# A change to a kernel

A Trainium2 kernel in raw Bass. Each change is traced through the code before it is run; then its result is given, and at the end why.

## The inputs

From the reference program:

~~~python
D_MODEL = 1024
BATCH = 1
SEQ = 1024
DEPTH = 1
DEC_BATCH = 1
DEC_SEQ = 64
PAST_LEN = 512
CHUNK = 64
D_MIX = D_MODEL
D_CONV = D_MIX // 4
D_ATT = D_MIX // 2
D_SC = D_MIX - D_CONV - D_ATT
N_HEADS_B = 8
HEAD_DIM_B = D_ATT // N_HEADS_B
CONV_A_WIDTH = 31
CONV_C_WIDTH = 3
BAND_CHUNKS = 8
BAND_PAST = BAND_CHUNKS * CHUNK
REL_CLIP = 128
N_REL = 2 * REL_CLIP + 1
N_MEM = 256
N_HEADS_X = 4
HEAD_DIM_X = D_MODEL // N_HEADS_X
D_FF = 4 * D_MODEL
EPS = 1e-6
NEG = -1e30
IN_COLS = 2 * D_CONV + 3 * D_ATT + 3 * D_SC
SPLITS = (D_CONV, 2 * D_CONV, 2 * D_CONV + D_ATT, 2 * D_CONV + 2 * D_ATT, 2 * D_CONV + 3 * D_ATT,
          2 * D_CONV + 3 * D_ATT + D_SC, 2 * D_CONV + 3 * D_ATT + 2 * D_SC)
kernel_name = 'hybrid_streaming_encoder_step'
~~~

## The kernel

This version passes the check below. Parts that the changes do not touch are left out, as marked.

~~~python
from contextlib import ExitStack
import numpy as np
import concourse.bass as bass
from concourse import mybir
F32 = mybir.dt.float32
F32R = mybir.dt.float32r
ACT = mybir.ActivationFunctionType
ALU = mybir.AluOpType
AX = mybir.AxisListType
P = 128
D = 1024
KT = D // P
# ... lines 13 to 15 left out
T = NCH * CH
# ... lines 17 to 33 left out
S_MEM, S_IN, S_OUT, S_XQ, S_XO, S_UP = 0, 16, 38, 46, 54, 62
# ... lines 35 to 42 left out
class Semaphores:
    def __init__(self, sem):
# ... lines 45 to 59 left out
        self.tile_done = sem("tile_done")
# ... lines 61 to 95 left out
        self.ya_done = sem("ya_done")
        self.gn_done = sem("gn_done")
        self.qk_sq = sem("qk_sq")
        self.qk_stat = sem("qk_stat")
        self.qk_root = sem("qk_root")
        self.qk_rc = sem("qk_rc")
        self.qk_nrm = sem("qk_nrm")
        self.bx_in = sem("bx_in")
        self.bx_done = sem("bx_done")
        self.ext_out = sem("ext_out")
        self.rep_out = sem("rep_out")
        self.bias_in = sem("bias_in")
        self.bias_ready = sem("bias_ready")
        self.cache_in = sem("cache_in")
        self.cache_out = sem("cache_out")
        self.kv_out = sem("kv_out")
        self.gq_ready = sem("gq_ready")
        self.rx_ready = sem("rx_ready")
        self.v_copy = sem("v_copy")
        self.s_done = sem("s_done")
        self.ttr_done = sem("ttr_done")
        self.exp_done = sem("exp_done")
        self.rec_done = sem("rec_done")
        self.o_div = sem("o_div")
        self.t_done = sem("t_done")
        self.pt_act = sem("pt_act")
        self.pt_dve = sem("pt_dve")
        self.pv_done = sem("pv_done")
        self.o_used = sem("o_used")
        self.o_sq = sem("o_sq")
        self.o_sum = sem("o_sum")
        self.o_nrm = sem("o_nrm")
        self.b_hi = sem("b_hi")
        self.b_lo = sem("b_lo")
        self.x2_in = sem("x2_in")
        self.y1_out = sem("y1_out")
        self.xs_sq = sem("xs_sq")
        self.xkv_in0 = sem("xkv_in0")
        self.xkv_in1 = sem("xkv_in1")
        self.xkv_in2 = sem("xkv_in2")
        self.xkv_in3 = sem("xkv_in3")
        self.x_s = sem("x_s")
        self.x_min = sem("x_min")
        self.x_exp = sem("x_exp")
        self.x_rec = sem("x_rec")
# ... lines 141 to 146 stand in the diff
        self.o_pad = sem("o_pad")
        self.y1_in = sem("y1_in")
        self.y2_out = sem("y2_out")
        self.w_inx0 = sem("w_inx0")
        self.w_inx1 = sem("w_inx1")
        self.t_x = sem("t_x")
        self.t_f = sem("t_f")
        self.t_hi = sem("t_hi")
        self.t_lo = sem("t_lo")
        self.sp_sum = sem("sp_sum")
        self.sp_hi = sem("sp_hi")
        self.sp_lo = sem("sp_lo")
        self.prod = sem("prod")
        self.p_copy = sem("p_copy")
        self.u_add = sem("u_add")
        self.u_rel = sem("u_rel")
        self.u_sq = sem("u_sq")
        self.q_t = sem("q_t")
        self.b11_out = sem("b11_out")
        self.b21_out = sem("b21_out")
        self.b22_out = sem("b22_out")
        self.t_out0 = sem("t_out0")
        self.t_out12 = sem("t_out12")
        self.a11_in = sem("a11_in")
        self.a21_in = sem("a21_in")
        self.ws_in0 = sem("ws_in0")
        self.ws_in1 = sem("ws_in1")
        self.r_in = [sem(f"r_in{i}") for i in range(8)]
        self.y2_back = sem("y2_back")
        self.s1_done = sem("s1_done")
        self.d_sum = sem("d_sum")
        self.d_whi = sem("d_whi")
        self.d_wlo = sem("d_wlo")
        self.d_rhi = sem("d_rhi")
        self.d_rlo = sem("d_rlo")
        self.d_pair = sem("d_pair")
        self.d_step = sem("d_step")
        self.d_read = sem("d_read")
        self.last_out = sem("last_out")
        self.stored = sem("stored")
class BandOperands:
    def __init__(self, V, KC, VC):
        self.V, self.KC, self.VC = V, KC, VC
def build(nc, xT, memT, slabs, wdn, params, rbrev, ctxa, ctxc, kcT, vc, mkcT, mvc,
          o_y, o_ca, o_cc, o_k, o_v, o_kc, o_vc, o_mk, o_mv):
    ctx = ExitStack()
    with ctx:
        base = (nc.sbuf_base + 31) // 32 * 32
        TB = 4 * T
        A0, B0, Y0, W0 = base, base + 16 * TB, base + 32 * TB, base + 40 * TB
        R0 = W0 + 3 * 8192
        def at(name, shape, dt, off):
            return nc.alloc_sbuf_tensor_at(name, shape, dt, offset=off, align_bytes=16)
        def sem(name):
            return ctx.enter_context(nc.semaphore(name))
        A = [at("A_hi", [P, KT * T], F32R, A0), at("A_lo", [P, KT * T], F32R, A0 + 8 * TB)]
        B = [at("B_hi", [P, KT * T], F32R, B0), at("B_lo", [P, KT * T], F32R, B0 + 8 * TB)]
        Y = at("Y", [P, KT * T], F32, Y0)
        RAW = at("w_raw", [P, 2, D], F32, W0)
        WH = at("w_hi", [P, 2, D], F32R, W0 + 8192)
        WL = at("w_lo", [P, 2, D], F32R, W0 + 16384)
        TT = at("square", [P, T], F32, R0)
        RSTD = at("rstd", [P, T], F32, R0 + TB)
        ACC = RSTD
        c0 = R0 + 2 * TB
# ... lines 212 to 220 left out
        GQ = at("gq_scaled", [P, 3], F32, c2 + 608)
        MIN = at("neg_max", [P, 6], F32, c2 + 640)
        SUM = at("exp_sum", [P, 6], F32, c2 + 672)
        REC = at("exp_rec", [P, 6], F32, c2 + 704)
        assert c2 + 736 <= nc.sbuf_usable_end
        MR = at("mem_raw", [P, 8, NMEM], F32, B0)
        MX = [at("mem_hi", [P, 8 * NMEM], F32R, B0 + 8192), at("mem_lo", [P, 8 * NMEM], F32R, B0 + 16384)]
        MSQ = at("mem_sq", [P, 8, NMEM], F32, B0 + 24576)
        KV = at("mem_kv", [P, 16, NMEM], F32, B0 + 32768)
        VMN = at("mem_v", [P, 2, D], F32, B0 + 49152)
        MSUM = at("mem_sum", [P, NMEM], F32, B0 + 57344)
        RM = at("mem_rstd", [P, NMEM], F32, B0 + 60416)
        RAWM = at("w_raw_mem", [P, 2, D], F32, B0 + 61440)
        def slot(name, i, dt=F32):
            return at(name, [P, T], dt, B0 + i * TB)
        UEW = CA + SEQ + CA + DEC
        UE = at("ua_ext", [P, 2, UEW], F32, B0)
        CAW = UEW - CA
        CAV = at("conv_acc", [P, 2, CAW], F32, B0 + 9216)
        QKV = [slot(f"q_raw{j}", (14, 8, 10, 12)[j]) for j in range(4)] \
            + [slot(f"k_raw{j}", (15, 9, 11, 13)[j]) for j in range(4)] \
            + [slot(f"v_raw{j}", 7 - j) for j in range(4)]
        BCC = slot("bc_c", 6)
        AT = []
        for r in range(2):
            o = A0 + 8 * r * TB
            AT.append(BandOperands(
                V=at(f"v{r}", [P, 9, P], F32, o + 4 * TB),
                KC=at(f"kc{r}", [P, 512], F32, o + 4 * TB + 9216),
                VC=at(f"vc{r}", [P, 4, P], F32, o + 4 * TB + 13312)))
        SS = [[at(f"scores{r}{h}", [P, 640], F32, B0 + o) for h, o in enumerate(offs)]
              for r, offs in enumerate(((9488, 12048), (14608, 0)))]
        BIAS = [at("bias0", [P, 2, 640], F32, B0 + TB), at("bias1", [P, 2, 640], F32, W0 + 18432)]
        PT = [at(f"pt{r}", [P, 4, 256], F32, W0 + 5120 * r) for r in range(2)]
        PT5 = [at(f"pt5{r}", [P, 256], F32, W0 + 5120 * r + 4096) for r in range(2)]
        RX = at("rec_heads", [P, 9, 2, 64], F32, R0)
        ESUM = at("exp_sums", [P, 36, 2], F32, c2)
        EREC = at("exp_recs", [P, 36, 2], F32, c2 + 288)
        BX = at("bias_ext", [8, 768], F32, B0 + 5 * TB)
        ext_d = nc.dram_tensor("bias_ext_d", [8, 768], F32, kind="Internal").ap()
        rep_d = nc.dram_tensor("bias_rep_d", [P, 8 * 768], F32, kind="Internal").ap()
        y1_d = nc.dram_tensor("y1_d", [KT, P, T], F32, kind="Internal").ap()
        OS = [at(f"o_sq{i}", [P, T], F32, A0 + i * TB) for i in range(2)]
        RAW2 = at("w_raw_b", [P, 2, D], F32, A0 + 2 * TB)
        W2 = [at("w_hi_b", [P, 2, D], F32R, A0 + 2 * TB + 8192), at("w_lo_b", [P, 2, D], F32R, A0 + 2 * TB + 16384)]
# ... lines 266 to 272 stand in the diff
        TF = [at(f"t{i}_raw", [P, 4, HT], F32, B0 + (8 + 2 * i) * TB) for i in range(4)]
        TX = {i: at(f"x1{i}_scaled", [P, 4, HT], F32, B0 + 2 * i * TB) for i in (1, 3)}
        WQ = [at("wq_hi", [P, 4, 512], F32R, W0 + 8192), at("wq_lo", [P, 4, 512], F32R, W0 + 16384)]
        RAWX = at("w_raw_x", [P, 2, D], F32, Y0)
        SW = at("w_sum", [P, 4, 512], F32, Y0 + 8192)
        TMP = at("prod_tmp", [P, 3, HT], F32, Y0 + 16384)
        HST = at("hid_stage", [P, 2, SEQ + DEC], F32, Y0 + 22912)
        TQ = [at("quad_sum0", [P, HT], F32, R0), at("quad_sum1", [P, HT], F32, R0 + 2176),
              at("quad_sum2", [P, HT], F32, Y0 + 31616)]
        U = HT + 2
        ZA11 = [at(f"a11_{z}", [P, 4, U], F32, B0 + o * TB) for z, o in enumerate((2, 10, 4, 12))]
        ZA21 = [at(f"a21_{z}", [P, 4, U], F32, o) for z, o in
                enumerate((B0 + 6 * TB, B0 + 14 * TB, A0 + 4 * TB, A0 + 6 * TB))]
        ZS = [at(f"s2_{z}", [P, 4, w], F32, o) for z, (w, o) in
              enumerate(((U, A0 + 12 * TB), (U, A0 + 14 * TB), (T, A0), (T, A0 + 8 * TB)))]
        RR = [[at(f"r_{n}_a", [P, 4, T], dt, A0 + o * TB)[:, :, HT:2 * HT],
               at(f"r_{n}_b", [P, 4, U], dt, B0 + o * TB)[:, :, 0:HT]]
              for n, dt, o in (("hi", F32R, 0), ("lo", F32R, 8), ("raw", F32, 8))]
        rd = nc.dram_tensor("quads_d", [7, KD, P, HT], F32, kind="Internal").ap()
        y2_d = nc.dram_tensor("y2_d", [KT, P, T], F32, kind="Internal").ap()
        def y(i):
            return Y[:, i * T:(i + 1) * T]
        SGM = [y(4), y(5)]
        PS = ctx.enter_context(nc.psum_tensor("ps", [P, 8, 512], F32))
        s = Semaphores(sem)
        w_in = [s.w_in0, s.w_in1]
        w_in_mem = [s.w_in_mem0, s.w_in_mem1]
        w_inx = [s.w_inx0, s.w_inx1]
        ws_in = [s.ws_in0, s.ws_in1]
        mem_in = [s.mem_in0, s.mem_in1]
        xkv_in = [s.xkv_in0, s.xkv_in1, s.xkv_in2, s.xkv_in3]
        def par_col(name, i=0):
            return PAR[:, _cols[name] + i:_cols[name] + i + 1]
        def ps_tile(par):
            return PS[:, 3 * par:3 * par + 3, 0:CH]
        def chunks(ap):
            return ap.rearrange("p (c n) -> p c n", n=CH)
        def act_split(e, sl, par, tile_needed):
            e.wait_ge(w_in[par], sl * 8 + (16 - 8 * par - 8 * S_IN // 2))
            e.wait_ge(s.tile_done, tile_needed)
            e.activation(WH[:, par], RAW[:, par], ACT.Copy).then_inc(s.w_hi, 1)
        def dve_split(e, sl, par):
            e.wait_ge(s.w_hi, sl + 1)
            e.tensor_tensor(WL[:, par], RAW[:, par], WH[:, par].bitcast(F32), ALU.subtract).then_inc(s.w_lo, 1)
        def act_split_mem(e, i, q):
            e.wait_ge((w_in if q < 2 else w_in_mem)[q % 2], i * 16 + 16)
            e.wait_ge(s.tile_done, i * 4 + (q - 1))
            e.activation(WH[:, q % 2], (RAW if q < 2 else RAWM)[:, q % 2], ACT.Copy).then_inc(s.w_hi, 1)
        def dve_split_mem(e, i, q):
            e.wait_ge(s.w_hi, i * 4 + (q + 1))
            e.tensor_tensor(WL[:, q % 2], (RAW if q < 2 else RAWM)[:, q % 2], WH[:, q % 2].bitcast(F32), ALU.subtract)\
                .then_inc(s.w_lo, 1)
        def act_split2(e, sl, par):
            e.wait_ge(w_in[par], 8 * (sl - par) + 16 - 8 * S_IN // 2)
            e.activation(W2[0][:, par], RAW2[:, par], ACT.Copy).then_inc(s.w_hi, 1)
        def dve_split2(e, sl, par):
            e.wait_ge(s.w_hi, sl + 1)
            e.tensor_tensor(W2[1][:, par], RAW2[:, par], W2[0][:, par].bitcast(F32), ALU.subtract).then_inc(s.w_lo, 1)
        def pe_part(e, par, wpar, X, ks, W=None, k0=0, woff=0, first=True, last=True, kwait=None):
            wh, wl = W or (WH, WL)
            for n, k in enumerate(ks):
# ... lines 334 to 336 left out
                for m, (wt, xt) in enumerate(((wh, X[0]), (wh, X[1]), (wl, X[0]))):
# ... lines 338 to 341 left out
            if last:
                ins.then_inc(s.tile_done, 1)
# ... lines 344 to 360 left out
        def pe_stat(e, cnt, srcs, bc_seen, bank=6):
# ... lines 362 to 365 left out
            for n, src in enumerate(srcs):
# ... lines 367 to 381 left out
        def act_bcast(e, cnt, dst):
            for pp in range(2):
                e.wait_ge(s.bc_done, cnt.bc + 1)
                e.activation(two_quarters(dst, pp), ps_half(), ACT.Copy).then_inc(s.bc_used, 1)
# ... lines 386 to 398 left out
        def keys(n):
            b = n % 9
            tiles = min(b + 1, 5)
            cols = 576 if b == 8 else 128 * tiles
            return tiles, cols, 640 - cols
# ... lines 404 to 447 left out
        def score_cols(n, h):
            cols = keys(n)[1]
            c0 = 0 if h == 0 else 1024 - max(0, cols - 512)
            return PS[:, 0:3].rearrange("p a b -> p (a b)")[:, c0:c0 + cols], c0
# ... lines 452 to 455 left out
        def xblocks(u):
            return 1 if u % 5 == 4 else 2
        def xexps(u):
            return 9 * (u // 5) + 2 * (u % 5)
        def xcols(u):
            p = u % 5
            return slice(256 * (p % 2), 256 * (p % 2) + 256) if p < 4 else slice(0, P)
        def xgroup(u):
            return 3 * (u // 5) + (u % 5) // 2, u % 5 in (1, 3, 4)
# ... lines 465 to 501 left out
        def stream_load(e, m):
            ii = {first: i for i, (first, _) in STREAM.items()}[m // 8 * 8]
# ... lines 504 to 528 left out
        def _(sp):
# ... lines 530 to 557 left out
            def load_kv(h):
                for n, src in enumerate((o_mk[2 * h:2 * h + 2].rearrange("k p n -> p k n"),
# ... lines 560 to 562 left out
                    sp.dma_start(XKV[h][:, n].rearrange("p (k n) -> p k n", k=2), src).then_inc(xkv_in[h], 16)
# ... lines 564 to 566 left out
            sp.wait_ge(s.tile_done, S_XQ)
            for h in range(3):
                load_kv(h)
            with sp.Fori(S_XQ // 2 + 1, S_XO // 2) as i:
                load(i, RAW)
            sp.wait_ge(s.tile_done, S_XO)
            load_kv(3)
            load(S_XO // 2, RAW2)
            with sp.Fori(S_XO // 2 + 1, S_UP // 2 + 1) as i:
# ... lines 576 to 623 left out
        def _(g):
            for k in range(KT):
# ... lines 626 to 631 left out
                if k == 0:
# ... lines 633 to 638 left out
                    for n, (ap, value) in enumerate((
# ... lines 640 to 672 left out
            def load_bias(j):
# ... lines 674 to 678 left out
                else:
                    g.wait_ge(s.w_lo, S_OUT)
                    g.wait_ge(s.tile_done, S_OUT)
# ... lines 682 to 723 left out
            for m in range(KT):
                g.wait_ge(s.tile_read, S_XO + m + 1)
# ... lines 726 to 728 left out
            def quads(hp):
# ... lines 730 to 740 left out
                g.tensor_tensor(TQ[0][:, :], b12, b11, ALU.subtract).then_inc(s.q_t, 1)
                g.wait_ge(s.q_t, 4 * hp + 1)
                g.tensor_tensor(TQ[1][:, :], b22, TQ[0][:, :], ALU.subtract).then_inc(s.q_t, 1)
                g.tensor_tensor(TQ[2][:, :], b22, b12, ALU.subtract).then_inc(s.q_t, 1)
# ... lines 745 to 752 left out
                g.tensor_tensor(TQ[0][:, :], b21, TQ[1][:, :], ALU.subtract).then_inc(s.q_t, 1)
# ... lines 754 to 797 left out
        def _(e):
            cnt = Count()
            e.wait_ge(s.const_ready, 5)
            e.activation(STA[:, 0:1], EPSC[:, :], ACT.Copy)
            e.wait_ge(w_in[0], 16)
            e.activation(WH[:, 0, 0:512], RAW[:, 0, 0:512], ACT.Copy).then_inc(s.w0_hi, 1)
            e.wait_ge(s.params_in, 16)
            for half in range(2):
                e.wait_ge(mem_in[half], 16)
                for k in range(4 * half, 4 * half + 4):
                    e.activation(MX[0][:, k * NMEM:(k + 1) * NMEM], MR[:, k], ACT.Copy,
                                 scale=par_col("norm_mem", k)).then_inc(s.mem_hi, 1)
                    if k == 1:
                        e.activation(WH[:, 0, 512:1024], RAW[:, 0, 512:1024], ACT.Copy).then_inc(s.w_hi, 1)
                if half:
                    e.wait_ge(w_in[1], 16)
                    e.activation(WH[:, 1], RAW[:, 1], ACT.Copy).then_inc(s.w_hi, 1)
            e.activation(MSQ[:, :, :], MR[:, :, :], ACT.Square).then_inc(s.mem_sq, 1)
            def x_hi(k):
                e.wait_ge(s.x_in, k * 16 + 16)
                e.wait_ge(s.params_in, 16)
                e.activation(A[0][:, bass.ds(k * T, T)], Y[:, bass.ds(k * T, T)], ACT.Copy,
# ... lines 820 to 856 left out
            for n in range(4):
                e.wait_ge(s.mv_tr, n + 1)
                e.activation(VMN[:, n // 2, (n % 2) * 512:(n % 2) * 512 + 512], PS[:, 6 + n % 2, :], ACT.Copy)\
# ... lines 860 to 863 left out
            def group_sq(tiles, ready, dst):
                for h in range(2):
                    e.wait_ge(*ready[h])
                    e.activation(dst[h], tiles[h], ACT.Square).then_inc(s.g_sq, 1)
            def rec_heads(j, part):
# ... lines 869 to 874 left out
                e.activation(RX[:, b0:b1], EREC[:, 9 * j + b0:9 * j + b1].unsqueeze(3).to_broadcast([P, b1 - b0, 2, 64]),
                             ACT.Copy).then_inc(s.rx_ready, 1)
            for i in range(4, 22):
# ... lines 878 to 889 left out
                if i == 11:
                    for c in range(4):
                        e.wait_ge(s.bc_done, cnt.bc + 1)
                        e.activation(BCC[:, quarter(c)], PS[:, 7, 0:QT], ACT.Copy).then_inc(s.bc_used, 1)
                        cnt.bc += 1
                if i == 18:
# ... lines 896 to 900 left out
                    e.activation(STA[:, :], PS[:, 7, 0:QT], ACT.Copy, scale=1.0 / 256).then_inc(s.stat_read, 1)
# ... lines 902 to 921 left out
            def exps(n):
                _, cols, _ = keys(n)
                for h in range(2):
                    e.wait_ge(s.ttr_done, 2 * n + h + 1)
                    m = 2 * (n % 2) + h
                    e.activation(SS[n % 2][h][:, 0:cols], SS[n % 2][h][:, 0:cols], ACT.Exp, bias=MIN[:, m:m + 1],
                                 scale=-1.0, accum_out=ESUM[:, n, h:h + 1]).then_inc(s.exp_done, 1)
            def o_out(n):
# ... lines 930 to 932 left out
                e.activation(y(2 + j)[:, q0:q0 + w], PS[:, 7, c0_:c0_ + w], ACT.Copy).then_inc(s.o_used, 1)
            def pt_copy(n):
# ... lines 935 to 938 left out
                e.activation(pt_piece(n, 0), PS[0:rows, 4, 0:w], ACT.Copy).then_inc(s.pt_act, 1)
# ... lines 940 to 945 left out
            def b_hi(k):
# ... lines 947 to 952 left out
                e.activation(B[0][:, k * T:(k + 1) * T], y(k), ACT.Copy).then_inc(s.b_hi, 1)
# ... lines 954 to 988 left out
            def residual(t0, i, par, norm, acc0):
                m = i * 2 + par
                e.wait_ge(s.tile_read, m + (t0 + 1))
                e.wait_ge(s.acc_done, m + acc0)
                if not isinstance(i, int):
                    act_split(e, m + (t0 + 2), par, m + (t0 + 1))
                e.activation(A[0][:, bass.ds(m * T, T)], Y[:, bass.ds(m * T, T)], ACT.Copy,
                             scale=PAR[:, bass.ds(m + _cols[norm], 1)]).then_inc(s.a_hi, 1)
                e.activation(TT[:, :], Y[:, bass.ds(m * T, T)], ACT.Square).then_inc(s.sq_done, 1)
            for par in range(2):
                residual(S_OUT, 0, par, "norm_x", 8)
            with e.Fori(1, 4) as i:
                for par in range(2):
                    residual(S_OUT, i, par, "norm_x", 8)
            act_root(e, cnt, D)
            act_bcast(e, cnt, RSTD)
            def xexp(u):
                e.wait_ge(s.x_min, u + 1)
                if u >= 3:
                    e.wait_ge(s.x_t, u - 2)
                    e.wait_ge(s.x_rec, u - 2)
                for b in range(xblocks(u)):
                    m = 2 * (u % 3) + b
                    e.activation(XS[:, u % 3, b], PS[:, u % 3, b * NMEM:(b + 1) * NMEM], ACT.Exp, bias=MIN[:, m:m + 1],
                                 scale=-1.0, accum_out=SUM[:, m:m + 1]).then_inc(s.x_exp, 1)
            for i in range(8):
                if i < 6:
                    act_split(e, S_XQ + i + 2, i % 2, S_XQ + i + 1)
                h = i // 2
                if i == 7:
                    xexp(0)
                    xexp(1)
                    xexp(2)
                if i % 2:
                    for k in range(2):
                        e.wait_ge(s.tile_read, S_XQ + 2 * h + k + 1)
                        if h:
                            e.wait_ge(s.stat_done, cnt.stat)
                        e.activation(XSQ[k][:, :], y(2 * h + k), ACT.Square).then_inc(s.xs_sq, 1)
                if i % 2 == 0 and i:
                    act_root(e, cnt, 256)
                    cnt.bc += 2
            def xpt_copy(u):
                q, _ = xgroup(u)
                e.wait_ge(s.x_t, u + 1)
# ... lines 1034 to 1042 stand in the diff
                for d in range(2):
                    lo, c, w = (512 * g, 0, 512) if g < 2 else (SEQ, 64, 64)
# ... lines 1045 to 1053 stand in the diff
                    act_root(e, cnt, 256)
                    cnt.bc += 2
                if done is not None:
                    xo_hi(done)
                done = q if last else None
                if u in (12, 13):
                    act_split2(e, S_XO + u - 12, u - 12)
            xo_hi(done)
            e.wait_ge(s.x_pv, N_XQ)
            for par in range(2):
                act_split(e, S_XO + 2 + par, par, S_XO)
            for par in range(2):
                residual(S_XO, 0, par, "norm_ff", 16)
            with e.Fori(1, 4) as i:
                for par in range(2):
                    residual(S_XO, i, par, "norm_ff", 16)
            def quad_scaled(i):
                if i == 1:
                    e.wait_ge(s.tile_done, S_XO + 8)
                    e.wait_ge(s.tile_read, S_XO + 8)
                lo = 0 if i == 1 else HT
                for k in range(4):
                    e.activation(TX[i][:, k], y(k)[:, lo:lo + HT], ACT.Copy, scale=par_col("norm_ff", k)).then_inc(s.t_x, 1)
            def t_hi(i):
                for k in range(4):
                    e.wait_ge(s.t_f, 4 * T_RAW.index(i) + k + 1)
                    if i == 3:
                        e.wait_ge(s.t_f, 16)
                    e.activation(TH[i][:, k], TF[i][:, k], ACT.Copy).then_inc(s.t_hi, 1)
            def hidden_std(j):
                e.wait_ge(s.tile_read, S_UP + j + 1)
                e.activation(HST[:, j], HST[:, j], ACT.Square).then_inc(s.u_sq, 1)
            def prod_copy(q):
                p, i = divmod(q, 7)
                if i > 2:
                    return
                e.wait_ge(s.prod, q + 1)
                if p:
                    e.wait_ge(s.u_add, 3 * (p - 1) + (1, 2, 3)[i])
                e.activation(halves(TMP[:, i]), ps_pair(bank(p, i)), ACT.Copy).then_inc(s.p_copy, 1)
            def left_hi(q):
                p, i = divmod(q, 7)
                if q < 2:
                    e.wait_ge(s.tile_done, S_UP + 1)
                elif q < 4:
                    e.wait_ge(s.tile_done, S_UP + 2)
# ... lines 1100 to 1107 left out
                e.activation(WQ[0][:, q % 4], left(p, i), ACT.Copy).then_inc(s.sp_hi, 1)
# ... lines 1109 to 1114 left out
            def down_hi(n):
# ... lines 1116 to 1126 left out
                e.activation(WQ[0][:, down_slot(n)], down_left(n), ACT.Copy).then_inc(s.d_whi, 1)
                e.wait_ge(s.r_in[n % 8], 16 * (n // 8 + 1))
                e.activation(down_right(0, n), down_right(2, n), ACT.Copy).then_inc(s.d_rhi, 1)
# ... lines 1130 to 1154 left out
        def _(e):
            cnt = Count()
            e.wait_ge(s.w0_hi, 1)
            e.tensor_tensor(WL[:, 0, 0:512], RAW[:, 0, 0:512], WH[:, 0, 0:512].bitcast(F32), ALU.subtract)\
                .then_inc(s.w0_lo, 1)
            e.wait_ge(s.params_in, 16)
            for half in range(2):
                for k in range(4 * half, 4 * half + 4):
                    e.wait_ge(s.mem_hi, k + 1)
                    sl = slice(k * NMEM, (k + 1) * NMEM)
                    e.scalar_tensor_tensor(MX[1][:, sl], MR[:, k], par_col("norm_mem", k), MX[0][:, sl].bitcast(F32),
                                           ALU.mult, ALU.subtract).then_inc(s.mem_lo, 1)
                    if k == 1:
                        e.wait_ge(s.w_hi, 1)
                        e.tensor_tensor(WL[:, 0, 512:1024], RAW[:, 0, 512:1024], WH[:, 0, 512:1024].bitcast(F32),
                                        ALU.subtract).then_inc(s.w_lo, 1)
# ... lines 1171 to 1174 left out
            def x_lo(k):
                e.wait_ge(s.a_hi, k + 1)
                e.scalar_tensor_tensor(A[1][:, bass.ds(k * T, T)], Y[:, bass.ds(k * T, T)],
                                       PAR[:, bass.ds(k + _cols["norm_mix"], 1)],
                                       A[0][:, bass.ds(k * T, T)].bitcast(F32), ALU.mult, ALU.subtract)\
# ... lines 1180 to 1183 left out
            def mem_evac(t, par):
                e.wait_ge(s.tile_done, t + 1)
# ... lines 1186 to 1213 left out
            def evac(i, dst):
                e.wait_ge(s.tile_done, S_IN + i + 1)
                e.wait_ge(s.bc_used, 2)
                e.tensor_tensor(chunks(dst), ps_tile(i % 2), chunks(RSTD[:, :]), ALU.mult).then_inc(s.tile_read, 1)
# ... lines 1218 to 1255 left out
            def conv_taps(n):
                for _ in range(n):
# ... lines 1258 to 1300 left out
            def ya_mean(pp):
                e.wait_ge(s.bc_done, cnt.bc + 1)
                for h in range(2):
                    ins = e.tensor_tensor(two_quarters(y(h), pp), two_quarters(y(h), pp), ps_half(), ALU.subtract)
# ... lines 1305 to 1411 left out
            def biased(n):
                _, cols, off = keys(n)
# ... lines 1414 to 1418 left out
                for h in range(2):
                    m = 2 * (n % 2) + h
                    e.tensor_tensor_reduce(
                        out=SS[n % 2][h][:, 0:cols], in0=score_cols(n, h)[0],
                        in1=BIAS[j % 2][:, h, off:off + cols], scale=1.0, scalar=3e38, op0=ALU.add, op1=ALU.min,
# ... lines 1424 to 1446 left out
            def b_lo(n, k):
                e.wait_ge(s.b_hi, n + 1)
                sl = slice(k * T, (k + 1) * T)
                e.tensor_tensor(B[1][:, sl], y(k), B[0][:, sl].bitcast(F32), ALU.subtract).then_inc(s.b_lo, 1)
# ... lines 1451 to 1509 left out
            def residual(t0, i, par, norm, src_in, acc0):
                m = i * 2 + par
                e.wait_ge(s.tile_done, m + (t0 + 1))
# ... lines 1513 to 1517 left out
                e.scalar_tensor_tensor(A[1][:, bass.ds(m * T, T)], ym, PAR[:, bass.ds(m + _cols[norm], 1)],
                                       A[0][:, bass.ds(m * T, T)].bitcast(F32), ALU.mult, ALU.subtract)\
# ... lines 1520 to 1530 left out
            def xevac(i):
                e.wait_ge(s.tile_done, S_XQ + i + 1)
                e.wait_ge(s.y1_out, 16 * (i + 1))
                e.wait_ge(s.sq_done, 16)
                e.wait_ge(s.a_lo, 16)
                e.tensor_tensor(chunks(y(i)), ps_tile(i % 2), chunks(RSTD[:, :]), ALU.mult).then_inc(s.tile_read, 1)
            def xq_nrm(h, pp):
                e.wait_ge(s.xs_sq, 2 * h + 2)
                e.wait_ge(s.bc_done, cnt.bc + 1)
                e.wait_ge(s.tile_read, S_XQ + 2 * h + 2)
                for k in range(2):
                    ins = e.scalar_tensor_tensor(two_quarters(y(2 * h + k), pp), two_quarters(y(2 * h + k), pp), GQ[:, 1 + k:2 + k],
                                                 ps_half(), ALU.mult, ALU.mult)
                ins.then_inc(s.bc_used, 1)
                cnt.bc += 1
            def xmin(u):
                nb = xblocks(u)
                m = 2 * (u % 3)
                e.wait_ge(s.x_s, u + 1)
                if u >= 3:
                    e.wait_ge(s.x_exp, xexps(u - 2))
                e.tensor_reduce(MIN[:, m:m + nb], PS[:, u % 3, 0:nb * NMEM].rearrange("p (b k) -> p b k", k=NMEM),
                                AX.X, ALU.min).then_inc(s.x_min, 1)
            def xnorm(u):
                nb = xblocks(u)
                m = 2 * (u % 3)
                e.wait_ge(s.x_exp, xexps(u + 1))
                if u >= 3:
                    e.wait_ge(s.x_p, u - 2)
                e.reciprocal(REC[:, m:m + nb], SUM[:, m:m + nb]).then_inc(s.x_rec, 1)
                e.wait_ge(s.x_rec, u + 1)
                e.tensor_tensor(XS[:, u % 3, 0:nb], XS[:, u % 3, 0:nb],
                                REC[:, m:m + nb].unsqueeze(2).to_broadcast([P, nb, NMEM]), ALU.mult)\
                    .then_inc(s.x_p, 1)
            dve_recip(e, cnt)
            cnt.bc += 2
            e.wait_ge(s.bc_used, cnt.used(cnt.bc))
            for i in range(8):
                if i < 6:
                    dve_split(e, S_XQ + i + 2, i % 2)
                if i == 7:
                    xmin(0)
                    xmin(1)
                    xnorm(0)
                    xmin(2)
                xevac(i)
                if i % 2 == 0 and i:
# ... lines 1578 to 1583 stand in the diff
                    lo, c, w = (512 * g, 0, 512) if g < 2 else (SEQ, 64, 64)
                    col = (2 * h + d) * T + lo
                    e.wait_ge(s.x_ohi, 2 * q + d + 1)
# ... lines 1587 to 1598 stand in the diff
                if u == 5:
                    dve_recip(e, cnt)
                if u in (6, 8):
                    xq_nrm(3, (u - 6) // 2)
                if u == 16:
                    for X in B:
                        e.wait_ge(s.stat_done, N_STAT_X + 4)
                        e.wait_ge(s.x_pv, 9)
                        e.memset(X[:, :].bitcast(F32).rearrange("p (k t) -> p k t", t=T)[:, :, TOK:T], 0.0)\
                            .then_inc(s.o_pad, 1)
                if u in (13, 14):
                    dve_split2(e, S_XO + u - 13, u - 13)
            xo_lo(done)
            for par in range(2):
                dve_split(e, S_XO + 2 + par, par)
            e.wait_ge(s.tile_read, S_XO)
            e.memset(ACC[:, :], 0.0).then_inc(s.acc_zero, 1)
            e.wait_ge(s.acc_zero, 2)
            for par in range(2):
                residual(S_XO, 0, par, "norm_ff", s.y1_in, 16)
            with e.Fori(1, 4) as i:
                for par in range(2):
                    residual(S_XO, i, par, "norm_ff", s.y1_in, 16)
                    dve_split(e, i * 2 + (S_XO + 2 + par), par)
            def relu_std(j):
                e.wait_ge(s.tile_done, S_UP + j + 1)
                e.wait_ge(s.t_f, 16)
                e.wait_ge(s.y2_out, 16 * KT)
                e.scalar_tensor_tensor(chunks(HST[:, j, 0:2 * CH]), PS[:, 3 * j:3 * j + 2, 0:CH], 0.0,
                                       chunks(RSTD[:, 0:2 * CH]), ALU.max, ALU.mult)
                e.scalar_tensor_tensor(HST[:, j, 2 * CH:TOK], PS[:, 3 * j + 2, 0:TOK - 2 * CH], 0.0,
                                       RSTD[:, 2 * CH:TOK], ALU.max, ALU.mult).then_inc(s.tile_read, 1)
            def t_raw(i):
                lo, hi = slice(0, HT), slice(HT, 2 * HT)
                n0 = 4 * T_RAW.index(i)
                for k in range(4):
                    g1, g2 = par_col("norm_ff", k), par_col("norm_ff", k + 4)
                    if i == 0:
                        e.wait_ge(s.t_x, k + 1)
                        src, g, sub = y(k)[:, hi], g1, TX[1][:, k]
                    elif i == 1:
                        e.wait_ge(s.t_f, k + 1)
                        src, g, sub = y(k + 4)[:, hi], g2, TF[0][:, k]
                    elif i == 3:
                        e.wait_ge(s.t_f, 4 * T_RAW.index(1) + k + 1)
# ... lines 1644 to 1647 left out
                    e.scalar_tensor_tensor(TF[i][:, k], src, g, sub, ALU.mult, ALU.subtract).then_inc(s.t_f, 1)
            def t_lo(i):
                for k in range(4):
                    e.wait_ge(s.t_hi, 4 * i + k + 1)
                    e.tensor_tensor(TL[i][:, k], TF[i][:, k], TH[i][:, k].bitcast(F32), ALU.subtract).then_inc(s.t_lo, 1)
            def left_sum(q):
# ... lines 1654 to 1662 left out
                elif i == 2:
                    e.wait_ge(s.sp_sum, 4 * p + 1)
                    e.tensor_tensor(SW[:, 1], SW[:, 0], a11, ALU.subtract).then_inc(s.sp_sum, 1)
                elif i == 4:
                    e.tensor_tensor(SW[:, 2], a11, a21, ALU.subtract).then_inc(s.sp_sum, 1)
                elif i == 5:
                    e.wait_ge(s.sp_sum, 4 * p + 2)
                    e.tensor_tensor(SW[:, 3], a12, SW[:, 1], ALU.subtract).then_inc(s.sp_sum, 1)
            def left_lo(q):
                p, i = divmod(q, 7)
                e.wait_ge(s.sp_hi, q + 1)
                e.tensor_tensor(WQ[1][:, q % 4], left(p, i), WQ[0][:, q % 4].bitcast(F32), ALU.subtract)\
# ... lines 1675 to 1700 left out
            def down_sum(n):
                ii, k = divmod(n, KD)
                if ii == 1:
# ... lines 1704 to 1708 left out
                    e.tensor_tensor(zone(ZS, k), zone(ZS, k), zone(ZA11, k), ALU.subtract).then_inc(s.d_sum, 1)
                elif ii == 2:
                    e.tensor_tensor(zone(ZA21, k), zone(ZA11, k), zone(ZA21, k), ALU.subtract).then_inc(s.d_sum, 1)
# ... lines 1712 to 1714 left out
                elif ii == 5:
                    stream_wait(e, ii, k)
                    e.tensor_tensor(stream_at(ii, k), stream_at(ii, k), zone(ZS, k), ALU.subtract).then_inc(s.d_sum, 1)
            def down_lo(n):
                e.wait_ge(s.d_whi, n + 1)
                e.tensor_tensor(WQ[1][:, down_slot(n)], down_left(n), WQ[0][:, down_slot(n)].bitcast(F32), ALU.subtract)\
                    .then_inc(s.d_wlo, 1)
                e.wait_ge(s.d_rhi, n + 1)
                e.tensor_tensor(down_right(1, n), down_right(2, n), down_right(0, n).bitcast(F32), ALU.subtract)\
# ... lines 1724 to 1773 left out
        def _(e):
            cnt = Count()
            e.wait_ge(s.const_ready, 6)
            def mem_tile(par, first=False):
                for k in range(KT):
# ... lines 1779 to 1782 left out
                    for m, (wt, xt) in enumerate(((WH, MX[0]), (WH, MX[1]), (WL, MX[0]))):
# ... lines 1784 to 1786 left out
                ins.then_inc(s.tile_done, 1)
# ... lines 1788 to 1973 left out
            def scores(n):
                j, b = divmod(n, 9)
                r, Q, K = AT[j % 2], QKV[j], QKV[4 + j]
                tiles, cols, _ = keys(n)
# ... lines 1978 to 1984 left out
                if b < 8:
                    k0 = P * max(0, b - 4)
                    tail = cols - 512
                    M = [(K, k0, min(512, cols), 0), (K, k0 + max(0, tail), min(512, cols), max(0, tail))]
# ... lines 1989 to 2009 left out
            def transposes(n):
                tiles, cols, _ = keys(n)
                for p in range(pieces(n)):
# ... lines 2013 to 2019 left out
                    for h in range(2):
                        e.wait_ge(s.exp_done, 2 * n + h + 1)
                        for kt in range(2 * p, min(2 * p + 2, tiles)):
                            w = min(P, cols - kt * P)
# ... lines 2024 to 2026 left out
            def values(n):
                j, b = divmod(n, 9)
                r = AT[j % 2]
                tiles, cols, _ = keys(n)
# ... lines 2031 to 2034 left out
                for kt in range(tiles):
# ... lines 2036 to 2039 left out
                    w = min(P, cols - kt * P)
# ... lines 2041 to 2108 left out
            with e.Fori(1, 4) as i:
                for par in range(2):
                    e.wait_ge(s.w_lo, i * 2 + (S_OUT + par + 1))
                    e.wait_ge(s.tile_read, i * 2 + (S_OUT + par - 1))
                    pe_tile(e, par, par, B)
            def xq_tile(i):
                e.wait_ge(s.w_lo, S_XQ + i + 1)
                e.wait_ge(s.tile_read, S_XQ + i - 1)
                pe_tile(e, i % 2, i % 2, A, kwait=(lambda k: e.wait_ge(s.a_lo, 9 + k)) if i == 0 else None)
            def xq_stat(h):
                e.wait_ge(s.xs_sq, 2 * h + 2)
                pe_stat(e, cnt, XSQ, cnt.used(cnt.bc))
            xq_tile(0)
            e.wait_ge(s.acc_done, 16)
            pe_stat(e, cnt, (ACC,), cnt.used(cnt.bc))
            assert cnt.stat == N_STAT_X, cnt.stat
            n_rc += 1
            e.wait_ge(s.w_lo, S_XQ + 2)
            e.wait_ge(s.tile_read, S_XQ)
            norm_tile(1)
            N_BC_X = cnt.bc
            for h in range(3):
                xq_tile(2 * h + 2)
                xq_stat(h)
                n_rc += 1
                i = 2 * h + 3
                e.wait_ge(s.w_lo, S_XQ + i + 1)
                e.wait_ge(s.tile_read, S_XQ + i - 1)
                if h < 2:
                    norm_tile(i)
            def xscores(u):
                h, p = divmod(u, 5)
                kk = 0 if p < 4 else 2
                e.wait_ge(s.bc_used, cnt.used(N_BC_X + 2 * h + (1, 1, 2, 2, 2)[p]))
                if p == 0:
                    e.wait_ge(xkv_in[h], 64)
                if u >= 3:
                    e.wait_ge(s.x_exp, xexps(u - 2))
                for b in range(xblocks(u)):
                    q0 = P * (2 * p + b) if p < 4 else TOK - P
                    for k in range(2):
                        ins = e.matmul(PS[:, u % 3, b * NMEM:(b + 1) * NMEM], y(2 * h + k)[:, q0:q0 + P],
                                       XKV[h][:, kk, k * NMEM:(k + 1) * NMEM], start=(k == 0), stop=(k == 1))
                ins.then_inc(s.x_s, 1)
            def xtransposes(u):
# ... lines 2154 to 2159 stand in the diff
                                          XS[:, u % 3, b, k * P:(k + 1) * P], ID[:, :])
                ins.then_inc(s.x_t, 1)
            def xvalues(q):
                h, g = divmod(q, 3)
# ... lines 2164 to 2169 stand in the diff
                    e.wait_ge(s.bc_used, cnt.used(cnt.bc))
                    e.wait_ge(s.stat_read, cnt.stat)
# ... lines 2172 to 2179 stand in the diff
                pe_part(e, i, i, B, ks, W=W2, first=ks[0] == 0, last=False)
            tile_part(7, range(4))
            pe_bcast(e, cnt, 0, rc_wait(n_rc))
            tile_part(7, (4,))
            pe_bcast(e, cnt, 1)
            e.wait_ge(s.tile_read, S_XO - 1)
            xscores(0)
            tile_part(7, (5,))
            xscores(1)
            tile_part(7, (6,))
            xscores(2)
            tile_part(7, (7,))
            done = None
            for u in range(N_XU):
                if u + 3 < N_XU:
                    xscores(u + 3)
                if u == 0:
                    e.wait_ge(s.tile_read, S_XO)
                xtransposes(u)
                if done is not None:
                    xvalues(done)
                if u == 3:
                    e.wait_ge(s.x_olo, 2)
                    xq_stat(3)
                if u == 6:
                    e.wait_ge(s.x_olo, 6)
                    n_rc += 1
                    pe_bcast(e, cnt, 0, rc_wait(n_rc))
                if u == 8:
                    e.wait_ge(s.x_olo, 8)
                    pe_bcast(e, cnt, 1)
                if u == 18:
                    e.wait_ge(s.x_olo, 18)
                    e.wait_ge(s.o_pad, 2)
                    e.wait_ge(s.x_exp, xexps(N_XU))
                    xo_part(0, (0, 1))
                if u == 19:
                    xo_part(0, (2, 3))
                q, last = xgroup(u)
                done = q if last else None
            xvalues(done)
            xo_part(0, (4, 5))
            e.wait_ge(s.x_pt, N_XU)
            xo_part(1, range(6))
            e.wait_ge(s.x_olo, 2 * N_XQ)
            for i in range(2):
                pe_part(e, i, i, B, (6, 7), W=W2, first=False)
            with e.Fori(1, 4) as i:
                for par in range(2):
                    e.wait_ge(s.w_lo, i * 2 + (S_XO + par + 1))
                    e.wait_ge(s.tile_read, i * 2 + (S_XO + par - 1))
# ... lines 2231 to 2249 left out
            def product(q):
# ... lines 2251 to 2277 left out
                for k in range(4):
                    if p == 0 and i in (1, 2, 4, 6):
                        e.wait_ge(s.t_lo, 4 * {1: 0, 2: 1, 4: 2, 6: 3}[i] + k + 1)
                    for m, (wx, xx) in enumerate(((0, 0), (0, 1), (1, 0))):
# ... lines 2282 to 2288 left out
            def down(n):
# ... lines 2290 to 2292 left out
                for g in range(4):
# ... lines 2294 to 2298 left out
                    for m, (wx, xx) in enumerate(((0, 0), (0, 1), (1, 0))):
# ... lines 2300 to 2312 left out
def layout(inp):
# ... lines 2314 to 2323 left out
    def cols(v):
        return v.reshape(-1, P).T
    par = np.concatenate([
        cols(f("norm_mix")[0]), cols(f("norm_x")[0]), cols(f("norm_ff")[0]), cols(f("norm_mem")[0]),
        cols(f("out_norm")[0]), cols(f("ln_a_g")[0]), cols(f("ln_a_b")[0]), cols(f("conv_a_b")[0]),
        cols(f("conv_a_w")[0]), cols(f("conv_c_w")[0]), cols(np.tile(f("q_norm")[0], 2)),
        cols(np.tile(f("k_norm")[0], 2)), cols(f("xq_norm")[0]), cols(f("xk_norm")[0])], axis=1)
# ... lines 2331 to 2361 left out
~~~

## The check

Each version is built for the chip and then run in the instruction-level simulator with its race detector on. The run must end, and the outputs must be finite and agree with the reference within bounds. A version can fail by a data race, a semaphore race, a deadlock, NaN or inf, wrong values, a read of memory that it has not written, or a refusal by the build. The simulator fills memory that was never written with NaN and refuses most reads of bytes that still belong to an earlier tile.

## Change 1, to the kernel above

~~~diff
--- before.py
+++ after.py
@@ -141,6 +141,9 @@
         self.x_p = sem("x_p")
         self.x_t = sem("x_t")
         self.x_pt = sem("x_pt")
+        self.x_ptlo = sem("x_ptlo")
+        self.xv_hi = sem("xv_hi")
+        self.xv_lo = sem("xv_lo")
         self.x_pv = sem("x_pv")
         self.x_ohi = sem("x_ohi")
         self.x_olo = sem("x_olo")
@@ -266,7 +269,11 @@
         XSQ = [at(f"xq_sq{i}", [P, T], F32, B0 + (6 + i) * TB) for i in range(2)]
         XKV = [at(f"xkv{h}", [P, 4, 512], F32, o) for h, o in
                enumerate((B0 + 10 * TB, B0 + 12 * TB, B0 + 14 * TB, A0 + 8 * TB))]
-        XPT = [at(f"xpt{r}", [P, 2, 512], F32, W0 + 8192 + 4096 * r) for r in range(2)]
+        XPT = [at(f"xpt{r}", [P, 2, 512], F32R, W0 + 8192 + 4096 * r) for r in range(2)]
+        XPL = [at(f"xptl{r}", [P, 2, 512], F32R, A0 + 10 * TB + 4096 * r) for r in range(2)]
+        XPS = [at(f"xpts{r}", [P, 2, P], F32, A0 + 10 * TB + 8192 + 1024 * r) for r in range(2)]
+        XVH = [at(f"xvh{h}", [P, 512], F32R, A0 + 10 * TB + 10240 + 2048 * h) for h in range(4)]
+        XVL = [at(f"xvl{h}", [P, 512], F32R, A0 + 10 * TB + 18432 + 2048 * h) for h in range(4)]
         XS = at("x_scores", [P, 3, 2, NMEM], F32, W0 + 16384)
         TH = [at(f"t{i}_hi", [P, 4, HT], F32R, B0 + 2 * i * TB) for i in range(4)]
         TL = [at(f"t{i}_lo", [P, 4, HT], F32R, B0 + (8 + 2 * i) * TB) for i in range(4)]
@@ -1034,9 +1041,14 @@
                 if q >= 2:
                     e.wait_ge(s.x_pv, q - 1)
                 cols = xcols(u)
-                e.activation(XPT[q % 2][:, :, cols],
-                             PS[:, 3 + u % 3, :].rearrange("p (k n) -> p k n", k=2)[:, :, 0:P * xblocks(u)], ACT.Copy)\
-                    .then_inc(s.x_pt, 1)
+                dst = XPT[q % 2][:, :, cols] if u % 5 < 4 else XPS[q % 2][:, :, :]
+                e.activation(dst, PS[:, 3 + u % 3, :].rearrange("p (k n) -> p k n", k=2)[:, :, 0:P * xblocks(u)],
+                             ACT.Copy).then_inc(s.x_pt, 1)
+            def xv_hi(h):
+                if h == 0:
+                    e.wait_ge(s.tile_done, S_XO)
+                e.wait_ge(xkv_in[h], 64)
+                e.activation(XVH[h][:, :], XKV[h][:, 1], ACT.Copy).then_inc(s.xv_hi, 1)
             def xo_hi(q):
                 h, g = divmod(q, 3)
                 e.wait_ge(s.x_pv, q + 1)
@@ -1045,9 +1057,12 @@
                     col = (2 * h + d) * T + lo
                     e.activation(B[0][:, col:col + w], PS[:, 6 + d, c:c + w], ACT.Copy).then_inc(s.x_ohi, 1)
             done = None
+            xv_hi(0)
             for u in range(N_XU):
                 q, last = xgroup(u)
                 xpt_copy(u)
+                if u in (2, 7, 12):
+                    xv_hi(u // 5 + 1)
                 if u + 3 < N_XU:
                     xexp(u + 3)
                 if u == 3:
@@ -1578,6 +1593,17 @@
                     dve_recip(e, cnt)
                     xq_nrm(i // 2 - 1, 0)
                     xq_nrm(i // 2 - 1, 1)
+            def xpt_lo(u):
+                q, _ = xgroup(u)
+                e.wait_ge(s.x_pt, u + 1)
+                if u % 5 < 4:
+                    cols = xcols(u)
+                    e.tensor_tensor(XPL[q % 2][:, :, cols],
+                                    PS[:, 3 + u % 3, :].rearrange("p (k n) -> p k n", k=2),
+                                    XPT[q % 2][:, :, cols].bitcast(F32), ALU.subtract).then_inc(s.x_ptlo, 1)
+            def xv_lo(h):
+                e.wait_ge(s.xv_hi, h + 1)
+                e.tensor_tensor(XVL[h][:, :], XKV[h][:, 1], XVH[h][:, :].bitcast(F32), ALU.subtract).then_inc(s.xv_lo, 1)
             def xo_lo(q):
                 h, g = divmod(q, 3)
                 for d in range(2):
@@ -1587,12 +1613,16 @@
                     e.tensor_tensor(B[1][:, col:col + w], PS[:, 6 + d, c:c + w], B[0][:, col:col + w].bitcast(F32),
                                     ALU.subtract).then_inc(s.x_olo, 1)
             done = None
+            xv_lo(0)
             for u in range(N_XU):
                 if u + 1 < N_XU:
                     xnorm(u + 1)
                 if u + 3 < N_XU:
                     xmin(u + 3)
                 q, last = xgroup(u)
+                xpt_lo(u)
+                if u in (3, 8, 13):
+                    xv_lo(u // 5 + 1)
                 if done is not None:
                     xo_lo(done)
                 done = q if last else None
@@ -2154,6 +2184,7 @@
                 e.wait_ge(s.x_p, u + 1)
                 if u >= 3:
                     e.wait_ge(s.x_pt, u - 2)
+                    e.wait_ge(s.x_ptlo, 4 * ((u - 2) // 5) + min((u - 2) % 5, 4))
                 for b in range(xblocks(u)):
                     for k in range(2):
                         ins = e.transpose(PS[:, 3 + u % 3, 256 * k + b * P:256 * k + (b + 1) * P],
@@ -2164,6 +2195,9 @@
                 vv = 1 if g < 2 else 3
                 w = 512 if g < 2 else P
                 e.wait_ge(s.x_pt, 5 * h + (2, 4, 5)[g])
+                if g < 2:
+                    e.wait_ge(s.x_ptlo, 4 * h + 2 * g + 2)
+                    e.wait_ge(s.xv_lo, h + 1)
                 if q:
                     e.wait_ge(s.x_olo, 2 * q)
                 if q in (0, 1, 3, 4):
@@ -2172,8 +2206,13 @@
                 for d in range(2):
                     for k in range(2):
                         v0 = k * NMEM + d * P
-                        ins = e.matmul(PS[:, 6 + d, 0:w], XKV[h][:, vv, v0:v0 + P], XPT[q % 2][:, k, 0:w],
-                                       start=(k == 0), stop=(k == 1))
+                        if g == 2:
+                            ins = e.matmul(PS[:, 6 + d, 0:w], XKV[h][:, vv, v0:v0 + P], XPS[q % 2][:, k],
+                                           start=(k == 0), stop=(k == 1))
+                            continue
+                        for m, (vt, pt) in enumerate(((XVH[h], XPT), (XVH[h], XPL), (XVL[h], XPT))):
+                            ins = e.matmul(PS[:, 6 + d, 0:w], vt[:, v0:v0 + P], pt[q % 2][:, k],
+                                           start=(k == 0 and m == 0), stop=(k == 1 and m == 2))
                 ins.then_inc(s.x_pv, 1)
             def xo_part(i, ks):
                 e.wait_ge(s.w_lo, S_XO + i + 1)
~~~

### Trace

**Step 1. Hunks in order.**
1. Three semaphores are added: `x_ptlo`, `xv_hi`, `xv_lo`.
2. `XPT` becomes F32R. New buffers from `A0 + 10 * TB`: `XPL` (2 x 4096 bytes), `XPS` (2 x 1024), `XVH` (4 x 2048), `XVL` (4 x 2048).
3. ACT `xpt_copy` writes `XPT`, or `XPS` when `u % 5 == 4`. New `xv_hi(h)` writes `XVH[h]` from `XKV[h][:, 1]`.
4. ACT calls `xv_hi(0)` before the loop, and `xv_hi(1..3)` at u = 2, 7, 12.
5. DVE gains `xpt_lo` (reads banks 3 to 5) and `xv_lo`.
6. DVE calls `xv_lo(0)` before the loop, `xpt_lo(u)` every trip, and `xv_lo(1..3)` at u = 3, 8, 13.
7. PE `xtransposes` waits on `x_ptlo`.
8. PE `xvalues` waits on `x_ptlo` and `xv_lo`.
9. PE runs three split products for g < 2, and plain fp32 from `XPS` for g = 2.

**Step 2. Does the PE wait in `xtransposes` match the increments?** `x_ptlo` rises only for u % 5 < 4, four per head. The wait is `4 * ((u - 2) // 5) + min((u - 2) % 5, 4)`.
- u = 3: 1, met by `xpt_lo(0)`, the last reader of bank 3.
- u = 6: u - 2 = 4 gives 4, so lows 0 to 3; tile 3 was the last user of bank 3.
- u = 7: 4 + 0; tile 4 has no low, and `x_pt >= 5` covers its ACT read.
- u = 8: 5, met by `xpt_lo(5)`.
- u = 19: u - 2 = 17 gives 12 + 2 = 14, lows up to u = 16.

Each DVE bank read follows ACT's read through `x_pt >= u + 1`, so the two engines do not meet on one bank. The counts are right.

**Step 3. Can the new waits close a cycle?** ACT's `xv_hi(0)` waits for `tile_done >= S_XO`, which PE reaches after `tile_part(7, (7,))`. The printed work before that point needs `tile_read S_XO - 1`, from `xevac(6)`, and nothing from ACT's later loop. DVE's `xv_lo(0)` stands after `xevac(7)` and waits for `xv_hi` 1.
- DVE u = 0: `xmin(3)` needs `x_s` 4, which PE posts before `xtransposes(0)`. `xpt_lo(0)` needs `x_pt` 1, which needs `x_p` 1, done by `xnorm(0)`.
- PE u = 2: `xvalues(0)` needs `x_pt` 2, `x_ptlo` 2 (DVE u = 1) and `xv_lo` 1.
- PE u = 4: `xvalues(1)` needs `x_ptlo` 4 (DVE u = 3) and `x_olo` 2 (DVE u = 2). DVE u = 3 also needs `xv_hi` 2, from ACT u = 2.
- PE u = 5: `xvalues(2)` needs `x_pt` 5 and `x_olo` 4, from DVE u = 4.
- Head 3: `xv_hi(3)` needs `xkv_in[3]` 64, loaded after `tile_done S_XO`.

No cycle appears in the printed lines.

**Step 4. Is reuse of `XPL` and `XPS` ordered?** `xpt_lo(5)` (q = 3) overwrites `XPL[1]`, last read by `xvalues(1)`. It waits for `x_pt` 6, and that ACT copy came after `x_pv >= 2`, so the order is transitive. `XPS` alternates with q = 2, 5, 8, 11 and is under the same `x_pv` wait.

**Step 5. Are `XKV` rows read before they are overwritten?** `XKV[0]` at `B0 + 10 * TB` is B_lo tiles 2 and 3, written by `xo_lo` for h = 1. `xv_lo(0)` follows `xv_hi(0)`, and PE waits for it in `xvalues(0)`, ahead of the `x_pv` and `x_ohi` that lead to those `xo_lo` writes. `XKV[1]` is overwritten from q = 6, long after u = 3. `XKV[2]` is overwritten from q = 9, after u = 8. Closed.

**Step 6. Are the operands legal?** `xpt_lo` has one PSUM input and one SBUF input, within the Trainium skill's PSUM page limit of one PSUM tensor for a VectorE instruction. Output widths are 512 fp32, one bank. `start` falls on the first of six products. Shapes agree: `[P, 2, 256]` on all three operands.

**Step 7. Do the new buffers fit in A's region?** First the value of T (its line is left out).
- `TMP` is 3 * HT * 4 = 22912 - 16384 = 6528 bytes, so HT = 544 and U = 546.
- `ZA11` slots are 4 * 546 * 4 = 8736 bytes at offsets 2 and 4 TB, which gives TB >= 4368.
- `BIAS[0]` runs from TB to TB + 5120, and the live scores begin at 9488, so TB <= 4368.

So TB = 4368, T = 1092 (3 x 364).

The new block: 8192 + 2048 + 8192 + 8192 = 26624 bytes. The room from `A0 + 10 * TB` to `B0 = base + 16 * TB` is 6 * 4368 = 26208 bytes. The block runs 416 bytes over. `XVL[3]` starts at +24576, so its columns 408 to 511 lie on B0 to B0 + 415, which is `B[0]` (B_hi), tile 0, columns 0 to 103. `at` places by explicit offset, and this kernel aliases buffers throughout, so nothing printed refuses it.

**Step 8. Are those bytes live when `XVL[3]` is written?** `xo_hi(0)` on ACT (q = 0, h = 0, g = 0, d = 0) writes `B[0][:, 0:512]` at u = 2. `xv_lo(3)` on DVE writes all 512 columns of `XVL[3]` at u = 13, over columns 0 to 103 of that data. No later `xo_hi` rewrites them: h = 0 is q = 0 to 2 only, and the `u == 16` memset covers only `TOK:T`. PE at u = 18 runs `xo_part(0, (0, 1))`, which reads B_hi tile 0. The Fori tiles over XO read it again.

So for tokens 0 to 103, the high part of the first 128 channels of head 0 is replaced by the low residual of head 3's V, close to zero. B_lo was computed earlier and stays a small residual. About an eighth of the output projection's input is lost for those tokens.

**Step 9. Would this show as a race instead?** The ACT write precedes the DVE write through `xv_hi >= 4`, posted by a later ACT instruction. DVE's own read in `xo_lo(0)` waited on `x_ohi` and is counted in `x_olo` 2, which PE waits for in `xvalues(1)`, ahead of the `x_pv` 2 that ACT waits for before it posts `xv_hi` 4. PE's read at u = 18 waits for `x_olo >= 18`, posted by `xo_lo(8)` at DVE u = 15, after the `XVL[3]` write. PE's read of `XVL[3]` waits for `xv_lo >= 4`. Every pair is ordered. The bytes are finite and written, so neither NaN nor an unwritten read follows.

**Step 10. Weighing.** Synchronisation, banks and shapes hold. The one fault is the 416-byte overrun of `XVL[3]` into B_hi, certain on every schedule and ordered, so it should go through silently and spoil `o_y` for tokens 0 to 103 through the cross-attention residual. The remaining doubt is whether the bound is loose enough to let the lost eighth through. The forecast is finite but wrong values.

Verdict before the run: it gives wrong values (chance of passing: 5 in 100).

### Result

The version read memory that it had not written, or went out of bounds.

~~~text
RuntimeError: Attempt to read data for sbuf tensor B_hi_51 (id: 8) accessed memory that's potentially conflicting with
  - xvl3_138 (line 202, 
~~~

## Trying a fix

Steps 7 and 8 found this: the message's `xvl3` is `XVL[3]`, whose last 416 bytes lie on `B_hi`; the text is cut after line 202. A repair must supply 416 bytes; the 544 unused after `XKV[3]` suffice without touching another live buffer.

~~~diff
--- before.py
+++ after.py
@@ -271,8 +271,8 @@
                enumerate((B0 + 10 * TB, B0 + 12 * TB, B0 + 14 * TB, A0 + 8 * TB))]
         XPT = [at(f"xpt{r}", [P, 2, 512], F32R, W0 + 8192 + 4096 * r) for r in range(2)]
-        XPL = [at(f"xptl{r}", [P, 2, 512], F32R, A0 + 10 * TB + 4096 * r) for r in range(2)]
-        XPS = [at(f"xpts{r}", [P, 2, P], F32, A0 + 10 * TB + 8192 + 1024 * r) for r in range(2)]
-        XVH = [at(f"xvh{h}", [P, 512], F32R, A0 + 10 * TB + 10240 + 2048 * h) for h in range(4)]
-        XVL = [at(f"xvl{h}", [P, 512], F32R, A0 + 10 * TB + 18432 + 2048 * h) for h in range(4)]
+        XPL = [at(f"xptl{r}", [P, 2, 512], F32R, A0 + 8 * TB + 8192 + 4096 * r) for r in range(2)]
+        XPS = [at(f"xpts{r}", [P, 2, P], F32, A0 + 8 * TB + 16384 + 1024 * r) for r in range(2)]
+        XVH = [at(f"xvh{h}", [P, 512], F32R, A0 + 8 * TB + 18432 + 2048 * h) for h in range(4)]
+        XVL = [at(f"xvl{h}", [P, 512], F32R, A0 + 8 * TB + 26624 + 2048 * h) for h in range(4)]
         XS = at("x_scores", [P, 3, 2, NMEM], F32, W0 + 16384)
         TH = [at(f"t{i}_hi", [P, 4, HT], F32R, B0 + 2 * i * TB) for i in range(4)]
~~~

`XKV[3]` ends at `A0 + 8 * TB + 8192`, where the block now starts. Its 26624 bytes end 34816 past `A0 + 8 * TB`, 128 short of `B0`. The start stays a multiple of 16. The 544 bytes gained belong to `A_lo` tile 1, dead after `tile_done` reaches `S_XO`, and the later `residual` writes wait for newer tiles. The counts are unchanged. What remains is a second fault in left-out lines or one that the first hid, which seems unlikely. Chance of passing: 90 in 100.

The patched version passed the check.

The pass confirms that the moved block lets every checked read through with values within bounds; the patched version was not run on a chip. The patch cures the fault: it takes the overlap away and gives up neither order nor any part of the change. What it gives up is slack: 128 bytes are left before `B0`. That no left-out line uses the 544 bytes in this phase is shown by the run alone.

## Why change 1 failed

The deciding rule comes from the stated check: most reads of bytes that now belong to another tensor are refused, even where semaphores order both writes and the read. Before the change this phase's printed buffers in A's upper half ended with `XKV[3]`, well short of `B0`. By the code a chip would be harmed too (not run): the projection would take V residuals for `B_hi` columns 0 to 103.

The trace in hindsight. Steps 7 and 8 found the real cause. The wrong turn is in step 9: "The bytes are finite and written, so neither NaN nor an unwritten read follows." That closed only half of the class, because the check also fails most reads of bytes that hold another tile's data, ordered or not. Step 7's "nothing printed refuses it" looked only at placement by `at`, and took the kernel's habit of aliasing as leave to alias. Aliases pass this check of reads when no other name's write to the bytes came between a name's own write and its read. Here no rewrite through `B[0]` came between the `XVL[3]` write and the read of `B[0]`. Step 8 had established that, which pointed to a refused read before any output could be compared. Step 10 inherited the error in "go through silently". The semaphore counts of step 2 and the order in step 3 hold.

To carry over. When buffers are placed by explicit offset, add up the block against the next live buffer in bytes. If an overlap is written between another tensor's write and its read, expect this simulator to refuse most such reads rather than to deliver wrong values, even where semaphores order all three.
